# A change to a kernel

A Trainium2 kernel in raw Bass. Each change is traced through the code before it is run; then its result is given, and at the end why.

## The inputs

From the reference program:

~~~python
D_MODEL = 1024
BATCH = 1
SEQ = 1024
DEPTH = 1
CHUNK = 64
HEAD_DIM = 64
RMS_EPS = 1e-6
NEG_INF = -1e30
A_HEADS = 8
A_KV_HEADS = 2
A_GROUP = A_HEADS // A_KV_HEADS
A_WINDOW = 128
A_WIN_CHUNKS = A_WINDOW // CHUNK
A_WIDTH = A_HEADS * HEAD_DIM
B_HEADS = 4
B_VDIM = 2 * HEAD_DIM
B_WIDTH = B_HEADS * B_VDIM
B_QBLOCK = 128
MIX_WIDTH = A_WIDTH + B_WIDTH
A_Q_COLS = A_HEADS * HEAD_DIM
A_K_COLS = A_KV_HEADS * HEAD_DIM
A_V_COLS = A_KV_HEADS * HEAD_DIM
A_G_COLS = A_WIDTH
B_Q_COLS = B_HEADS * 2 * HEAD_DIM
B_K_COLS = B_HEADS * 2 * HEAD_DIM
B_V_COLS = B_WIDTH
B_G_COLS = B_WIDTH
IN_WIDTH = A_Q_COLS + A_K_COLS + A_V_COLS + A_G_COLS + B_Q_COLS + B_K_COLS + B_V_COLS + B_G_COLS
kernel_name = "hybrid_swa_sink_diffattn_alibi_sandwich"
_drawn_inputs = setup_inputs
def setup_inputs(seed: int = 0) -> dict:
    key = jax.random.key(seed)
    ks = jax.random.split(key, 12)
    f32 = jnp.float32
    return {
        "x": jax.random.normal(ks[0], (BATCH, SEQ, D_MODEL), f32),
        "w_in": jax.random.normal(ks[1], (DEPTH, D_MODEL, IN_WIDTH), f32) * D_MODEL ** -0.5,
        "w_out": jax.random.normal(ks[2], (DEPTH, MIX_WIDTH, D_MODEL), f32) * MIX_WIDTH ** -0.5,
        "pre_norm_g": 1.0 + 0.05 * jax.random.normal(ks[3], (DEPTH, D_MODEL), f32),
        "post_norm_g": 1.0 + 0.05 * jax.random.normal(ks[4], (DEPTH, D_MODEL), f32),
        "sinks": 0.5 * jax.random.normal(ks[5], (DEPTH, A_HEADS), f32),
        "lambda_q1": 0.1 * jax.random.normal(ks[6], (DEPTH, HEAD_DIM), f32),
        "lambda_k1": 0.1 * jax.random.normal(ks[7], (DEPTH, HEAD_DIM), f32),
        "lambda_q2": 0.1 * jax.random.normal(ks[8], (DEPTH, HEAD_DIM), f32),
        "lambda_k2": 0.1 * jax.random.normal(ks[9], (DEPTH, HEAD_DIM), f32),
        "subln_g": 1.0 + 0.05 * jax.random.normal(ks[10], (DEPTH, B_VDIM), f32),
    }
def setup_inputs(seed=0):
    import zlib
    import numpy as np
    out = dict(_drawn_inputs(seed))
    spreads = {}
    factors = {'sinks': 8.0, 'lambda_q1': 3.073, 'lambda_k2': 8.0}
    for name, (base, spread) in spreads.items():
        noise = np.random.default_rng([zlib.crc32(name.encode()), seed]).standard_normal(out[name].shape)
        drawn = base * np.exp(spread * noise) if base else spread * noise
        out[name] = __import__('jax').numpy.asarray(drawn.astype(out[name].dtype))
    for name, factor in factors.items():
        out[name] = (out[name] * factor).astype(out[name].dtype)
    return out
~~~

## The kernel

This version passes the check below. Parts that the changes do not touch are left out, as marked.

~~~python
import math
import concourse.bass as bass
from concourse import mybir
P = 128
SEQ, D_MODEL = 1024, 1024
CHUNK, HEAD_DIM = 64, 64
EPS = 1e-6
MASKED = -1e30
A_HEADS, A_KV = 8, 2
A_PAIRS = A_HEADS // A_KV
A_WIDTH = A_HEADS * HEAD_DIM
B_HEADS, B_WIDTH = 4, 512
TILES = SEQ // P
KT = D_MODEL // P
CHUNKS = SEQ // CHUNK
STEPS_A = CHUNKS // 2
HALF = 512
LAMBDA_INIT = 0.8 - 0.6 * math.exp(-0.3 * 0)
SCALE = 1.0 / math.sqrt(HEAD_DIM)
AQ, AK = 0, A_WIDTH
AV = AK + A_KV * HEAD_DIM
AG = AV + A_KV * HEAD_DIM
BQ = AG + A_WIDTH
BK = BQ + B_WIDTH
BV = BK + B_WIDTH
BG = BV + B_WIDTH
V_WIDTH = B_WIDTH + A_KV * HEAD_DIM
VG = V_WIDTH // 2
UNITS = [("qB", 0), ("kB", 0), ("qB", 1), ("kA", 0), ("kB", 1), ("qB", 2), ("qA", 0), ("kB", 2),
         ("qA", 1), ("qA", 2), ("qA", 3), ("qB", 3), ("kB", 3), ("gB", 0), ("gB", 1), ("gB", 2),
         ("gA", 0), ("gA", 1), ("gA", 2), ("gA", 3), ("gB", 3)]
NU = len(UNITS)
GATES = [n for n, (kind, _) in enumerate(UNITS) if kind in ("gA", "gB")]
PLAIN = [n for n, (kind, _) in enumerate(UNITS) if kind in ("qA", "kA")]
STACKED = [n for n, (kind, _) in enumerate(UNITS) if kind in ("qB", "kB")]
B_ORDER = [0, 2, 1, 3]
PASSES = 3
LOWS = 4
PIECES = 6
KP = KT * PASSES // PIECES
RAW, SPLIT = 2, 3
WARM_UP = 8
K_MAJOR = 7
V_BANKS = 4
HIGH_AGAIN = [[], [], [], [0, 1], [2, 3], [4], [5, 6], [7]]
Y_PARTS = 3
OUT_FROM = 2 * PIECES * (NU - 2) + PIECES
FIRST_PIECES = 24
B_UNITS = B_HEADS * TILES
PIECES_BESIDE = ([9, 4, 3, 4, 4, 5, 3, 7] + [5, 5, 2, 3, 6, 5, 2, 8] + [5, 5, 3, 4, 3, 5, 3, 6]
                 + [6, 6, 6, 6, 6, 5, 5, 5]
                 + [4, 7, 7, 6, 3, 6, 5, 5] + [6, 1, 5])
SCORES_FIRST = {1, 2, 3, 10, 11, 17, 18, 37}
PIECE_BETWEEN = {16, 36, 37}
OUT_EVERY = 2
def slope_a(h):
    return 2.0 ** (-8.0 * (h + 1) / A_HEADS)
def slope_b(h):
    return 2.0 ** (-8.0 * (h + 1) / B_HEADS)
def make_schedule():
    steps, later, held = [], [], []
    pieces = [(n, half, p) for n in range(NU) for half in range(2) for p in range(PIECES)]
    at = 0
    def take(count):
        nonlocal at
        for n, half, p in pieces[at:at + count]:
            if half == 0 and p == 0 and n + 2 < NU:
                steps.append(("split", n + 2))
            steps.append(("project", n, half, p))
            if half == 0 and p < LOWS and n + 2 < NU:
                steps.append(("low", n + 2, p))
            if p < PIECES - 1:
                continue
            kind, head = UNITS[n]
            if kind == "kB" and head and ("b_scores", head * TILES - 1) not in steps:
                held.append((n, half))
            else:
                store(n, half)
        at = min(at + count, len(pieces))
    def store(n, half):
        steps.append(("store", n, half))
        if n not in PLAIN:
            later.append(("gate" if n in GATES else "store_low", n, half))
    def vector_parts():
        steps.extend(later)
        later.clear()
    order = [("b", u) for u in range(3 * TILES)] + [("a", p) for p in range(STEPS_A)]
    order += [("b", u) for u in range(3 * TILES, B_UNITS)]
    place = {unit: n for n, unit in enumerate(order)}
    turns = {}
    for unit, n in place.items():
        turns.setdefault(n + 1, []).insert(0, unit)
    steps += [("split", 0), ("split", 1)]
    take(FIRST_PIECES)
    vector_parts()
    for slot in range(len(order) + 3):
        kind, now = order[slot] if slot < len(order) else (None, None)
        count = PIECES_BESIDE[slot]
        last = order[slot - 1] if 0 < slot <= len(order) else (None, None)
        if last[0] == "b" and last[1] != 3 * TILES:
            steps.append(("b_mix", last[1]))
        before = order[slot - 2] if 2 <= slot < len(order) + 2 else (None, 0)
        finishing = before[0] == "b" and before[1] % 4 == 3
        if finishing:
            steps.append(("b_finish", before[1] // 4))
        if last[0] == "a":
            steps.append(("a_weights", 2 * last[1] + 1))
        turning = sorted(turns.get(slot, []))
        first = [("b_transpose", unit, 0) if which == "b" else ("a_transpose", 2 * unit)
                 for which, unit in turning[:1]]
        if kind == "b":
            assert {("kB", now // TILES), ("qB", now // TILES)} <= set(UNITS[:at // (2 * PIECES)])
            first.append(("b_scores", now))
        elif kind == "a":
            first.append(("a_scores", now))
        if slot in SCORES_FIRST:
            first.reverse()
        steps += first[:1]
        if slot in PIECE_BETWEEN and len(first) == 2:
            take(1)
            count -= 1
        steps += first[1:]
        vector_parts()
        for n, (which, unit) in enumerate(turning):
            if n:
                steps.append(("b_transpose", unit, 0))
            if which == "b" and unit % TILES >= 4:
                if n or kind is None:
                    take(1)
# ... lines 130 to 141 left out
                    steps.append(("a_exp", 2 * now))
                steps.append(("a_transpose", 2 * unit + 1))
            now_taken = 2 if which == "a" else 1 + finishing
            take(now_taken)
            count -= now_taken
            if which == "a" and kind == "b":
                steps.append(("b_mix", now))
            if kind == "a":
                if which == "b":
                    steps.append(("a_exp", 2 * now))
                steps += [("a_exp", 2 * now + 1), ("a_weights", 2 * now), ("a_scale", 2 * now)]
            steps.append((f"{which}_values", unit))
            if which == "b" and unit % 4 == 3:
                steps.append(("b_square", unit // 4))
        if kind == "b" and not turning:
            steps.append(("b_exp", now))
        if kind == "a":
            steps.append(("a_scale", 2 * now + 1))
        take(1)
        count -= 1
        if kind != "a":
            vector_parts()
        if finishing:
            steps.append(("b_finish_transpose", before[1] // 4))
        take(max(0, count))
    last = (NU - 1) * 2 * PIECES
    outs = list(range(KT))
    while at < len(pieces):
        take(1)
        vector_parts()
        if outs and at >= OUT_FROM and at % OUT_EVERY == 0:
            steps.append(("split_out", outs.pop(0)))
        if at == last + PIECES + 1:
            steps += [("y_split", 0), ("y_split", 1)]
    steps += [("split_out", k) for k in outs]
    for t in range(TILES):
        if t + 2 < TILES:
            steps.append(("y_split", t + 2))
        steps += [("out_project", t, 0), ("out_project", t, 1), ("post", t)]
    return steps
SCHEDULE = make_schedule()
def hybrid_layer(nc, x, xT, w_in, w_out, g_columns, post_norm_g, sinks, lambda_q1, lambda_k1,
                 lambda_q2, lambda_k2, subln_g, out):
    F32, F32R = mybir.dt.float32, mybir.dt.float32r
    ALU, ACT = mybir.AluOpType, mybir.ActivationFunctionType
    base = (nc.sbuf_base + 31) // 32 * 32
    KB = 1024
    def place(name, at_kb, shape, dtype=F32):
        return nc.alloc_sbuf_tensor_at(name, shape, dtype, offset=base + int(at_kb * KB))
# ... lines 191 to 213 left out
    on_b = place("on_b", 201.75, [P, 4, P])
    gate = place("gate", 203.75, [P, HALF])
    junk = place("junk", 205.75, [P, P])
# ... lines 217 to 225 left out
    ones = place("ones", 119.5, [P, P])
    wo_hi = place("wo_hi", 96, [P, KT, D_MODEL], F32R)
    wo_lo = place("wo_lo", 128, [P, KT, D_MODEL], F32R)
    wo_raw = place("wo_raw", 128, [P, KT, D_MODEL])
    post_g = place("post_g", 201.75, [P, D_MODEL])
    x_res = place("x_res", 76, [P, 2, D_MODEL])
    y_out = place("y_out", 88, [P, 2, D_MODEL])
    taken = [0]
    def column(width):
        taken[0] += width
        assert taken[0] <= 392
        return small[:, taken[0] - width:taken[0]]
    g_column = column(KT)
    x_scale = column(TILES)
    min_b = column(2 * B_UNITS)
    sum_b = column(2 * B_UNITS)
    x_mean = sum_b[:, 0:TILES]
    inv_b = column(2 * B_UNITS)
    mix_b = column(B_UNITS)
    square_b = column(4)
    mean_b = column(4)
    rms_b = column(4)
    scale_b = column(4)
    min_a = column(4 * A_PAIRS)
    sum_a = column(4 * A_PAIRS)
    sink_arg = column(4 * A_PAIRS)
    sink_w = column(4 * A_PAIRS)
    total_a = column(4 * A_PAIRS)
    inv_a = column(4 * A_PAIRS)
    neg_half = column(TILES)
    sink_in = column(A_HEADS)
    neg_sink = column(A_PAIRS)
    neg_slope = column(A_PAIRS)
    q_scale = column(A_PAIRS)
    sub_g = column(1)
    out_g = column(1)
    lam_dot = column(2)
    lam_exp = column(2)
    lam_dif = column(1)
    neg_lam = column(1)
    y_square = square_b
    y_mean = mean_b
    y_scale = rms_b
    scores = nc.alloc_psum_tensor("scores", [P, 2048], F32)
    proj = nc.alloc_psum_tensor("proj", [P, 2, HALF], F32)
    banks = nc.alloc_psum_tensor("banks", [P, 1024], F32)
    turned = banks[:, 0:512]
    mixed = banks[:, 512:1024]
    x_sums = mixed[:, VG:VG + TILES]
    scale_rows = banks
    def sem(name):
        return nc.alloc_semaphore(name)
# ... lines 278 to 311 left out
    wv_hi_late = sem("wv_hi_late")
    wv_lo_late = sem("wv_lo_late")
    v_projected = sem("v_projected")
    v_stored = sem("v_stored")
    w_hi_ready = sem("w_hi_ready")
    w_lo_ready = sem("w_lo_ready")
    projected = sem("projected")
    plain_stored = sem("plain_stored")
    stack_hi = sem("stack_hi")
    stack_lo = sem("stack_lo")
    tanh_done = sem("tanh_done")
    gate_done = sem("gate_done")
    gated = sem("gated")
    b_scored = sem("b_scored")
    b_biased = sem("b_biased")
    b_exped = sem("b_exped")
    b_inverted = sem("b_inverted")
    b_ratio = sem("b_ratio")
    b_mixed = sem("b_mixed")
    b_valued = sem("b_valued")
    b_squared = sem("b_squared")
    b_meaned = sem("b_meaned")
    b_rooted = sem("b_rooted")
    b_scaled = sem("b_scaled")
    turned_full = sem("turned_full")
    turned_read = sem("turned_read")
    mixed_read = sem("mixed_read")
    a_scored = sem("a_scored")
    a_biased = sem("a_biased")
    a_sinked = sem("a_sinked")
    a_exped = sem("a_exped")
    a_summed = sem("a_summed")
    a_inverted = sem("a_inverted")
    a_weighted = sem("a_weighted")
    a_valued = sem("a_valued")
    wo_hi_ready = sem("wo_hi_ready")
    wo_lo_ready = sem("wo_lo_ready")
    y_hi_ready = sem("y_hi_ready")
    y_lo_ready = sem("y_lo_ready")
    out_projected = sem("out_projected")
    y_squared = sem("y_squared")
    y_meaned = sem("y_meaned")
    y_rooted = sem("y_rooted")
    y_weighted = sem("y_weighted")
    y_added = sem("y_added")
    def by_chunk(tokens):
        return tokens.rearrange("p (c q) -> p c q", q=CHUNK)
    def a_half(j, half):
        return qT_A[:, j // 2, half * CHUNKS // 2:(half + 1) * CHUNKS // 2, j % 2, :]
    def a_scores_at(c, j):
        return 1024 * (c // 2 % 2) + 512 * (j // 2) + 2 * P * (c % 2) + P * (j % 2)
    def a_weights_of(c):
        return a_weights[c // 2 % 2][:, c % 2]
    def y_parts(t, to):
        tokens = slice(P * t, P * t + P)
        a_parts = [(to[:, 2 * r:2 * r + 2, tokens].rearrange("p s (c q) -> p s c q", q=CHUNK),
                    qT_A[:, r, 2 * t:2 * t + 2].rearrange("p c s q -> p s c q")) for r in range(2)]
        return a_parts + [(to[:, A_PAIRS:KT, tokens], out_B[:, :, tokens])]
    def token_parts(k):
        return [slice(0, HALF), slice(HALF, SEQ)] if k < 2 else [slice(0, SEQ)]
    def part_count(k, part=None):
        before = sum(len(token_parts(m)) for m in range(k))
        return before + (len(token_parts(k)) if part is None else part + 1)
    def v_bank(n):
        if n < 4:
            return scores[:, HALF * n:HALF * n + VG]
        if n < 6:
            return proj[:, n - 4, 0:VG]
        if n < TILES:
            return (mixed if n < K_MAJOR else turned)[:, 0:VG]
        bank = n % V_BANKS
        return scores[:, HALF * bank:HALF * bank + VG]
    def wait_v_bank(engine, n):
        earlier = n - TILES if n < TILES + V_BANKS else n - V_BANKS
        engine.wait_ge(v_stored, earlier + 1)
    def halves_done(kind, index, half):
        return 2 * UNITS.index((kind, index)) + half + 1
    def plain_count(kind, index, half):
        return 2 * PLAIN.index(UNITS.index((kind, index))) + half + 1
    def stack_count(n, half):
        parts = [2 if UNITS[m][0] == "qB" else 4 for m in STACKED]
        at = STACKED.index(n)
        return 2 * sum(parts[:at]) + parts[at] * (half + 1)
    turned_users = [s for s in SCHEDULE
                    if s[0] in ("b_transpose", "b_finish_transpose", "a_transpose")]
    def turned_count(*step):
        return turned_users.index(step) + 1
    mixed_users = [s for s in SCHEDULE if s[0] == "a_values" or s[0] == "b_values" and s[1] % 4 == 3]
    def mixed_before(step):
        at = SCHEDULE.index(step)
        return sum(SCHEDULE.index(s) < at for s in mixed_users)
    def mixed_parts(u, r):
        parts = [1 + (v % TILES >= TILES // 2) for v in range(u + 1)]
        return sum(parts[:u]) + min(r + 1, parts[u])
    def gate_count(n, half):
        return 2 * GATES.index(n) + half + 1
    def proj_user(n, half):
        return 2 * TILES + 2 * n + half
    def wait_proj_free(engine, filling):
        before = filling - 2
# ... lines 412 to 419 left out
        elif n in STACKED:
# ... lines 421 to 424 left out
    def unit_columns(n):
        kind, i = UNITS[n]
        if kind == "kA":
            return [(AK, P)]
        if kind in ("qA", "gA"):
            first = (AQ if kind == "qA" else AG) + HEAD_DIM * i
            return [(first, HEAD_DIM), (first + A_PAIRS * HEAD_DIM, HEAD_DIM)]
        return [({"qB": BQ, "kB": BK, "gB": BG}[kind] + P * i, P)]
    def out_rows(k):
        if k < A_PAIRS:
            return [(HEAD_DIM * k, HEAD_DIM), (HEAD_DIM * (k + A_PAIRS), HEAD_DIM)]
        return [(A_WIDTH + P * B_ORDER[k - A_PAIRS], P)]
    def load_count(n):
        return sum(16 * len(unit_columns(m)) for m in range(n % RAW, n + 1, RAW))
    v_runs = [(BV + VG, B_WIDTH - VG, 0), (AV, P, B_WIDTH - VG)]
    x_slabs = xT.rearrange("(k p) t -> p k t", p=P)
    with nc.Block() as block:
        @block.sync
        def _(sp):
# ... lines 444 to 451 left out
            def load_small():
                sp.dma_start(sink_in, sinks[0:1, :].to_broadcast([P, A_HEADS])).then_inc(small_loaded, 16)
                sp.dma_start(sub_g, subln_g.rearrange("a e -> e a")).then_inc(small_loaded, 16)
                for v, vector in enumerate((lambda_q1, lambda_k1, lambda_q2, lambda_k2)):
                    sp.dma_start(lam_in[:, v, 0:HEAD_DIM],
                                 vector[0:1, :].to_broadcast([P, HEAD_DIM])).then_inc(small_loaded, 16)
            def load_w(n):
                if n >= RAW:
                    sp.wait_ge(w_hi_ready, n - RAW + 1)
                    sp.wait_ge(w_lo_ready, LOWS * (n - RAW + 1))
                to = 0
                for first, count in unit_columns(n):
                    sp.dma_start(w_raw[:, n % RAW, :, to:to + count],
                                 w_cols[:, :, first:first + count]).then_inc(w_loaded[n % RAW], 16)
                    to += count
            def load_wo(k):
                to = 0
                for first, count in out_rows(k):
                    sp.dma_start(wo_raw[to:to + count, k, :],
                                 w_out[0, first:first + count, :]).then_inc(wo_loaded[k], 16)
                    to += count
# ... lines 473 to 481 left out
            for n in range(2, NU):
                load_w(n)
            sp.wait_ge(turned_full, len(turned_users))
            for k in range(KT):
                load_wo(k)
            sp.wait_ge(projected, 2 * NU)
            sp.wait_ge(gated, 2 * len(GATES))
            sp.dma_start(post_g[:, :],
                         post_norm_g[0:1, :].to_broadcast([P, D_MODEL])).then_inc(post_g_loaded, 16)
            for t in range(TILES):
                if t >= 2:
# ... lines 493 to 497 left out
        def _(pool):
            def low_weights(n, part):
                k = slice(part * KT // LOWS, (part + 1) * KT // LOWS)
                pool.wait_ge(w_hi_ready, n + 1)
                nc.gpsimd.tensor_tensor(w_lo[:, n % SPLIT, k], w_raw[:, n % RAW, k],
                                        w_hi[:, n % SPLIT, k].bitcast(F32), ALU.subtract).then_inc(w_lo_ready, 1)
            def root(out_, in_, width, done):
                nc.gpsimd.tensor_tensor(out_, in_, neg_half[:, 0:width], ALU.pow).then_inc(done, 1)
            nc.gpsimd.memset(ones[:, :], 1.0).then_inc(ones_made, 1)
            nc.gpsimd.memset(neg_half, -0.5).then_inc(half_made, 1)
            nc.gpsimd.memset(ident[:, :], 0.0).then_inc(ident_made, 1)
            pool.wait_ge(ident_made, 1)
            nc.gpsimd.affine_select(out=ident[:, :], in_=ident[:, :], compare_op=ALU.not_equal, fill=1.0,
                                    base=0, pattern=[[-1, P]], channel_multiplier=1).then_inc(ident_made, 1)
            nc.gpsimd.iota(dist_b[:, :], [[-1, SEQ]], base=SEQ - P, channel_multiplier=1,
                           allow_small_or_imprecise_dtypes=True).then_inc(dist_made, 1)
            nc.gpsimd.iota(dist_a[:, 1, :], [[-1, P]], base=CHUNK, channel_multiplier=1,
                           allow_small_or_imprecise_dtypes=True).then_inc(dist_made, 1)
            pool.wait_ge(half_made, 1)
            for part in range(KT // 2):
                if part == 2:
                    pool.wait_ge(x_meaned, 1)
                    root(x_scale, x_mean, TILES, x_scaled)
                k = slice(2 * part, 2 * part + 2)
                pool.wait_ge(wv_hi_late, part + 1)
                nc.gpsimd.tensor_tensor(wv_lo[:, 1, k], wv_raw[:, 1, k], wv_hi[:, 1, k].bitcast(F32),
                                        ALU.subtract).then_inc(wv_lo_late, 1)
            for n in (0, 1):
                for part in range(LOWS):
                    low_weights(n, part)
            for step, *i in SCHEDULE:
                if step == "low":
                    low_weights(*i)
                elif step == "b_square":
                    f = i[0]
                    pool.wait_ge(b_squared, 4 * f + 4)
                    nc.gpsimd.tensor_scalar(mean_b, square_b, 1.0 / P, EPS, ALU.mult,
                                            ALU.add).then_inc(b_meaned, 1)
                    pool.wait_ge(b_meaned, f + 1)
                    if f:
                        pool.wait_ge(b_scaled, f)
                    root(rms_b, mean_b, 4, b_rooted)
                elif step == "a_scale":
                    c = i[0]
                    pool.wait_ge(a_inverted, c + 1)
                    w = a_weights_of(c)
                    r = inv_a[:, 4 * (c % 4):4 * (c % 4) + 4].unsqueeze(2).to_broadcast([P, A_PAIRS, P])
                    nc.gpsimd.tensor_tensor(w, w, r, ALU.mult).then_inc(a_weighted, 1)
                elif step == "post":
                    t = i[0]
                    pool.wait_ge(y_meaned, t + 1)
                    root(y_scale[:, t % 2:t % 2 + 1], y_mean[:, t % 2:t % 2 + 1], 1, y_rooted)
        @block.scalar
        def _(act):
            def high_x(k):
                for part, tokens in enumerate(token_parts(k)):
                    act.wait_ge(x_loaded[k + part if k == 0 else k + 1], 16)
                    nc.scalar.activation(hT_hi[:, k, tokens], x_all[:, k, tokens], ACT.Copy,
                                         scale=g_column[:, k:k + 1]).then_inc(h_hi_ready, 1)
            def square_x(k):
                if k >= 3:
                    act.wait_ge(squares_added, k - 2)
                to = squared[k % 2] if k else square_sum
                nc.scalar.activation(to[:, :], x_all[:, k, :], ACT.Square).then_inc(x_squared, 1)
            def store_v(n):
                g, t = divmod(n, TILES)
                act.wait_ge(v_projected, n + 1)
                nc.scalar.activation(v_sb[:, t, VG * g:VG * (g + 1)], v_bank(n), ACT.Copy,
                                     scale=x_scale[:, t:t + 1]).then_inc(v_stored, 1)
            def high_again(t):
                tokens = slice(P * t, P * t + P)
                act.wait_ge(x_normed, KT)
                act.wait_ge(v_projected, TILES + t + 1)
                nc.scalar.activation(hT_hi[:, :, tokens], x_all[:, :, tokens], ACT.Copy).then_inc(h_hi_again, 1)
            def high_weights(n):
                act.wait_ge(w_loaded[n % RAW], load_count(n))
                if n >= SPLIT:
                    act.wait_ge(projected, 2 * (n - SPLIT) + 2)
                nc.scalar.activation(w_hi[:, n % SPLIT], w_raw[:, n % RAW], ACT.Copy).then_inc(w_hi_ready, 1)
# ... lines 577 to 603 left out
            for step, *i in SCHEDULE:
                if step == "split" and i[0] >= 2:
                    high_weights(i[0])
                elif step == "split_out":
                    k = i[0]
                    act.wait_ge(wo_loaded[k], 16 * len(out_rows(k)))
                    act.wait_ge(turned_full, len(turned_users))
                    nc.scalar.activation(wo_hi[:, k, :], wo_raw[:, k, :], ACT.Copy).then_inc(wo_hi_ready, 1)
                elif step == "store":
# ... lines 613 to 617 left out
                    if kind == "qB":
                        for m in range(2):
                            own = slice(HEAD_DIM * m, HEAD_DIM * (m + 1))
                            nc.scalar.activation(q_stack[head][m][own, tokens], source[own, :], ACT.Copy,
                                                 scale=SCALE / slope_b(head)).then_inc(stack_hi, 1)
                    elif kind == "kB":
                        if head:
# ... lines 625 to 633 left out
                    elif kind == "qA":
                        act.wait_ge(slopes_made, 4 * A_PAIRS)
                        nc.scalar.activation(a_half(head, half), by_chunk(source), ACT.Copy,
                                             scale=q_scale[:, head:head + 1]).then_inc(plain_stored, 1)
                    else:
                        g = gate_count(n, half) - 1
                        if g:
                            act.wait_ge(gated, g)
                        nc.scalar.activation(gate[:, :], source, ACT.Tanh, scale=0.5).then_inc(tanh_done, 1)
                elif step == "b_exp":
                    u = i[0]
                    keys = P * (u % TILES + 1)
                    for m in range(2):
                        w = weights_1[:, 0:keys] if m else weights_0[:, u % 2, 0:keys]
                        act.wait_ge(b_biased, 2 * u + m + 1)
                        nc.scalar.activation(w, w, ACT.Exp, scale=-1.0, bias=min_b[:, 2 * u + m:2 * u + m + 1],
                                             accum_out=sum_b[:, 2 * u + m:2 * u + m + 1]).then_inc(b_exped, 1)
                elif step == "b_transpose":
                    u, r = i
                    blocks = min(4, u % TILES + 1 - 4 * r)
                    if u:
                        act.wait_ge(b_valued, u)
                    if u == 3 * TILES:
                        act.wait_ge(a_valued, STEPS_A)
                    act.wait_ge(turned_full, turned_count("b_transpose", u, r))
                    nc.scalar.activation(weightsT[:, 4 * r:4 * r + blocks, :],
                                         turned[:, 0:P * blocks].rearrange("p (b q) -> p b q", q=P),
                                         ACT.Copy).then_inc(turned_read, 1)
                elif step == "b_square":
                    f = i[0]
                    act.wait_ge(b_valued, 4 * f + 4)
                    if f:
                        act.wait_ge(b_meaned, f)
                    for j in range(4):
                        u = 4 * f + j
                        if 4 * f + j:
                            act.wait_ge(b_squared, 4 * f + j)
                        nc.scalar.activation(junk[:, :], mixed[:, P * j:P * j + P], ACT.Square,
                                             scale=inv_b[:, 2 * u:2 * u + 1],
                                             accum_out=square_b[:, j:j + 1]).then_inc(b_squared, 1)
                elif step == "b_finish_transpose":
                    f = i[0]
                    act.wait_ge(turned_full, turned_count("b_finish_transpose", f))
                    act.wait_ge(consts_made, 5)
                    tokens = slice(HALF * (f % 2), HALF * (f % 2) + HALF)
                    nc.scalar.activation(out_B[:, B_ORDER.index(f // 2), tokens], turned[:, :],
                                         ACT.Copy, scale=out_g).then_inc(turned_read, 1)
                elif step == "a_exp":
                    c = i[0]
                    s = 4 * (c % 4)
                    for j in range(A_PAIRS):
                        w = a_weights_of(c)[:, j, :]
                        act.wait_ge(a_biased, 4 * c + j + 1)
                        nc.scalar.activation(w, w, ACT.Exp, scale=-1.0, bias=min_a[:, s + j:s + j + 1],
                                             accum_out=sum_a[:, s + j:s + j + 1]).then_inc(a_exped, 1)
                    act.wait_ge(a_sinked, c + 1)
                    nc.scalar.activation(sink_w[:, s:s + 4], sink_arg[:, s:s + 4], ACT.Exp).then_inc(a_exped, 1)
                elif step == "a_transpose":
                    c = i[0]
                    if c >= 2:
                        act.wait_ge(a_valued, c // 2)
                    else:
                        act.wait_ge(b_valued, 3 * TILES)
                    act.wait_ge(turned_full, turned_count("a_transpose", c))
                    nc.scalar.activation(a_weightsT[:, c % 2], turned[:, :].rearrange("p (j q) -> p j q", q=P),
                                         ACT.Copy).then_inc(turned_read, 1)
# ... lines 700 to 707 left out
                elif step == "out_project":
# ... lines 709 to 716 left out
                    nc.scalar.activation(turned, scores[:, at:at + HALF], ACT.Square, scale=D_MODEL ** -0.5,
                                         accum_out=y_square[:, s:s + 1]).then_inc(y_squared, 1)
                elif step == "post":
                    t = i[0]
# ... lines 721 to 726 left out
        def _(dve):
            def low_x(k):
                for part, tokens in enumerate(token_parts(k)):
                    dve.wait_ge(h_hi_ready, part_count(k, part))
                    nc.vector.scalar_tensor_tensor(hT_lo[:, k, tokens], x_all[:, k, tokens], g_column[:, k:k + 1],
                                                   hT_hi[:, k, tokens].bitcast(F32), ALU.mult,
                                                   ALU.subtract).then_inc(h_lo_ready, 1)
            def low_wv(k):
                if k:
                    dve.wait_ge(wv_hi_ready, k)
                else:
                    dve.wait_ge(wv_first, 1)
                nc.vector.tensor_tensor(wv_lo[:, 0, k], wv_raw[:, 0, k], wv_hi[:, 0, k].bitcast(F32),
                                        ALU.subtract).then_inc(wv_lo_ready, 1)
            def add_squares(k):
                dve.wait_ge(x_squared, k + 1)
                if k > 1:
                    dve.wait_ge(squares_added, k - 1)
                nc.vector.tensor_tensor(square_sum[:, :], square_sum[:, :], squared[k % 2][:, :],
                                        ALU.add).then_inc(squares_added, 1)
            def constants():
                dve.wait_ge(small_loaded, 16 * 6)
                for d in range(2):
                    a, b = (lam_in[:, v, 0:HEAD_DIM] for v in (2 * d, 2 * d + 1))
                    nc.vector.tensor_tensor_reduce(out=junk[:, HEAD_DIM * d:HEAD_DIM * (d + 1)], in0=a, in1=b,
                                                   scale=1.0, scalar=0.0, op0=ALU.mult, op1=ALU.add,
                                                   accum_out=lam_dot[:, d:d + 1]).then_inc(consts_made, 1)
                for side, part in enumerate((slice(0, CHUNK), slice(CHUNK, P))):
                    nc.vector.tensor_scalar(neg_sink[part, :], sink_in[part, side::2], -1.0, None,
                                            ALU.mult).then_inc(consts_made, 1)
                nc.vector.tensor_scalar(out_g, sub_g, 0.5 * (1.0 - LAMBDA_INIT), None,
                                        ALU.mult).then_inc(consts_made, 1)
                for j in range(A_PAIRS):
                    for side, part in enumerate((slice(0, CHUNK), slice(CHUNK, P))):
# ... lines 761 to 768 left out
                for d in (dist_b[:, :], dist_a[:, 1, :]):
                    nc.vector.scalar_tensor_tensor(d, d, -1.0, d, ALU.mult, ALU.min).then_inc(dist_ready, 1)
                dve.wait_ge(dist_ready, 3)
                nc.vector.memset(dist_b[0:CHUNK, SEQ - CHUNK:SEQ], MASKED).then_inc(dist_ready, 1)
                nc.vector.tensor_copy(dist_a[:, 0, CHUNK:P], dist_a[:, 1, CHUNK:P]).then_inc(dist_ready, 1)
                nc.vector.memset(dist_a[:, 0, 0:CHUNK], MASKED).then_inc(dist_ready, 1)
            def make_lambda():
                dve.wait_ge(lam_exped, 1)
                nc.vector.tensor_tensor(lam_dif, lam_exp[:, 1:2], lam_exp[:, 0:1],
                                        ALU.subtract).then_inc(consts_made, 1)
                dve.wait_ge(consts_made, 6)
                nc.vector.tensor_scalar(neg_lam, lam_dif, LAMBDA_INIT, None, ALU.subtract).then_inc(consts_made, 1)
# ... lines 781 to 790 left out
            dve.wait_ge(x_summed, 1)
            nc.vector.tensor_scalar(x_mean, x_sums, 1.0 / D_MODEL, EPS, ALU.mult, ALU.add).then_inc(x_meaned, 1)
            dve.wait_ge(x_scaled, 1)
            for t in range(TILES):
                nc.vector.tensor_scalar(diagonals[:, P * t:P * t + P], ident[:, :], x_scale[:, t:t + 1], None,
                                        ALU.mult).then_inc(diagonals_made, 1)
            constants()
            dve.wait_ge(scale_spread, 2)
            for k in range(KT):
                nc.vector.scalar_tensor_tensor(x_all[:, k, :], x_all[:, k, :], g_column[:, k:k + 1],
                                               scale_rows[:, :], ALU.mult, ALU.mult).then_inc(x_normed, 1)
            for t in range(TILES):
                tokens = slice(P * t, P * t + P)
# ... lines 804 to 811 left out
            for step, *i in SCHEDULE:
                if step == "store_low":
# ... lines 814 to 818 left out
                    for m in range(2):
                        own = slice(HEAD_DIM * m, HEAD_DIM * (m + 1))
                        other = slice(HEAD_DIM * (1 - m), HEAD_DIM * (2 - m))
                        if kind == "qB":
                            q = q_stack[head][m]
                            nc.vector.scalar_tensor_tensor(
                                q[other, tokens], source[own, :], SCALE / slope_b(head), q[own, tokens].bitcast(F32),
                                ALU.mult, ALU.subtract).then_inc(stack_lo, 1)
                        else:
                            for part in (own, other):
# ... lines 829 to 831 left out
                elif step == "gate":
# ... lines 833 to 839 left out
                    nc.vector.scalar_tensor_tensor(gate[:, :], gate[:, :], 1.0, source,
                                                   ALU.add, ALU.mult).then_inc(gate_done, 1)
                    dve.wait_ge(gate_done, g + 1)
                    if kind == "gB":
                        dve.wait_ge(turned_read, turned_count("b_finish_transpose", 2 * head + half))
                    else:
                        dve.wait_ge(mixed_read, mixed_users.index(("a_values", STEPS_A - 1)) + 1)
                    nc.vector.tensor_tensor(o, by_chunk(gate[:, :]), o, ALU.mult).then_inc(gated, 1)
                elif step == "split_out":
                    k = i[0]
# ... lines 850 to 852 left out
                elif step == "b_mix":
# ... lines 854 to 856 left out
                    pair = slice(2 * u, 2 * u + 2)
                    nc.vector.reciprocal(inv_b[:, pair], sum_b[:, pair]).then_inc(b_inverted, 1)
                    dve.wait_ge(b_inverted, u + 1)
                    nc.vector.tensor_scalar(mix_b[:, u:u + 1], sum_b[:, 2 * u:2 * u + 1],
                                            inv_b[:, 2 * u + 1:2 * u + 2], neg_lam, ALU.mult,
                                            ALU.mult).then_inc(b_ratio, 1)
                    dve.wait_ge(b_ratio, u + 1)
                    for first in range(0, keys, HALF):
                        part = slice(first, min(first + HALF, keys))
                        w0, w1 = weights_0[:, u % 2, part], weights_1[:, part]
                        nc.vector.scalar_tensor_tensor(w0, w1, mix_b[:, u:u + 1], w0, ALU.mult,
                                                       ALU.add).then_inc(b_mixed, 1)
                elif step == "b_scores":
                    u = i[0]
                    keys = P * (u % TILES + 1)
                    if u >= 2:
                        dve.wait_ge(turned_full, turned_count("b_transpose", u - 2, ((u - 2) % TILES) // 4))
                    if u:
                        dve.wait_ge(b_mixed, mixed_parts(u - 1, 1))
                    if u == 3 * TILES:
                        dve.wait_ge(turned_full, turned_count("a_transpose", CHUNKS - 3))
                    if u == 3 * TILES + 1:
                        dve.wait_ge(turned_full, turned_count("a_transpose", CHUNKS - 1))
                    for m in range(2):
                        dve.wait_ge(b_scored, 2 * u + m + 1)
                        nc.vector.tensor_tensor_reduce(
                            out=weights_1[:, 0:keys] if m else weights_0[:, u % 2, 0:keys],
                            in0=scores[:, 1024 * m:1024 * m + keys],
                            in1=dist_b[:, SEQ - keys:SEQ], scale=-slope_b(u // TILES), scalar=-MASKED,
                            op0=ALU.add, op1=ALU.min,
                            accum_out=min_b[:, 2 * u + m:2 * u + m + 1]).then_inc(b_biased, 1)
                elif step == "b_finish":
                    f = i[0]
                    dve.wait_ge(b_rooted, f + 1)
                    inv_0 = inv_b[:, 8 * f:8 * f + 8].rearrange("p (u m) -> p u m", m=2)[:, :, 0]
                    nc.vector.tensor_tensor(scale_b, rms_b, inv_0, ALU.mult).then_inc(b_scaled, 1)
                    dve.wait_ge(b_scaled, f + 1)
                    if f:
                        dve.wait_ge(turned_full, turned_count("b_finish_transpose", f - 1))
                    nc.vector.tensor_tensor(on_b[:, :, :], mixed.rearrange("p (u e) -> p u e", e=P),
                                            scale_b.unsqueeze(2).to_broadcast([P, 4, P]),
                                            ALU.mult).then_inc(mixed_read, 1)
                elif step == "a_scores":
                    p = i[0]
                    if p == 0:
                        dve.wait_ge(slopes_made, 4 * A_PAIRS)
                        dve.wait_ge(b_mixed, mixed_parts(3 * TILES - 1, 1))
                    elif p == 1:
                        dve.wait_ge(turned_full, turned_count("b_transpose", 3 * TILES - 1, 1))
                    else:
                        dve.wait_ge(turned_full, turned_count("a_transpose", 2 * p - 3))
                    dve.wait_ge(a_scored, p + 1)
                    for c in (2 * p, 2 * p + 1):
                        s = 4 * (c % 4)
                        for j in range(A_PAIRS):
                            nc.vector.tensor_tensor_reduce(
                                out=a_weights_of(c)[:, j, :],
                                in0=scores[:, a_scores_at(c, j):a_scores_at(c, j) + P],
                                in1=dist_a[:, min(c, 1), :], scale=neg_slope[:, j:j + 1],
                                scalar=neg_sink[:, j:j + 1], op0=ALU.add, op1=ALU.min,
                                accum_out=min_a[:, s + j:s + j + 1]).then_inc(a_biased, 1)
                        dve.wait_ge(a_biased, 4 * c + 4)
                        nc.vector.tensor_tensor(sink_arg[:, s:s + 4], min_a[:, s:s + 4], neg_sink,
                                                ALU.subtract).then_inc(a_sinked, 1)
                elif step == "a_weights":
# ... lines 922 to 924 left out
                    nc.vector.tensor_tensor(total_a[:, s:s + 4], sum_a[:, s:s + 4], sink_w[:, s:s + 4],
                                            ALU.add).then_inc(a_summed, 1)
                    dve.wait_ge(a_summed, c + 1)
                    nc.vector.reciprocal(inv_a[:, s:s + 4], total_a[:, s:s + 4]).then_inc(a_inverted, 1)
                elif step == "a_values":
                    p = i[0]
                    dve.wait_ge(a_valued, p + 1)
                    nc.vector.tensor_scalar(qT_A[:, :, 2 * p:2 * p + 2].rearrange("p r c s q -> p r c (s q)"),
                                            mixed.rearrange("p (c r x) -> p r c x", c=2, r=2),
                                            0.5, None, ALU.mult).then_inc(mixed_read, 1)
                elif step == "y_split":
                    t = i[0]
# ... lines 937 to 940 left out
                elif step == "post":
# ... lines 942 to 947 left out
                    for half in range(2):
# ... lines 949 to 951 left out
                        if half:
                            nc.vector.scalar_tensor_tensor(
                                y_mean[:, t % 2:t % 2 + 1], y_square[:, s:s + 1], EPS, y_square[:, s + 1:s + 2],
                                ALU.add, ALU.add).then_inc(y_meaned, 1)
                        nc.vector.tensor_tensor(y_out[:, t % 2, cols], scores[:, at:at + HALF], post_g[:, cols],
                                                ALU.mult).then_inc(y_weighted, 1)
                    dve.wait_ge(y_weighted, 2 * t + 2)
                    dve.wait_ge(res_loaded[t % 2], 16 * (t // 2 + 1))
                    dve.wait_ge(y_rooted, t + 1)
                    for half in range(2):
                        cols = slice(HALF * half, HALF * half + HALF)
                        nc.vector.scalar_tensor_tensor(y_out[:, t % 2, cols], y_out[:, t % 2, cols],
                                                       y_scale[:, t % 2:t % 2 + 1], x_res[:, t % 2, cols],
                                                       ALU.mult, ALU.add).then_inc(y_added, 1)
        @block.tensor
        def _(pe):
            V_PASSES = ((hT_hi, wv_hi), (hT_lo, wv_hi), (hT_hi, wv_lo))
            def project_v(n, k, p):
                g, t = divmod(n, TILES)
                h, w = V_PASSES[p]
                return nc.tensor.matmul(v_bank(n), h[:, k, P * t:P * t + P], w[:, g, k, :],
                                        start=(k == 0 and p == 0), stop=(k == KT - 1 and p == PASSES - 1))
# ... lines 974 to 1021 left out
            for step, *i in SCHEDULE:
# ... lines 1023 to 1043 left out
                elif step == "b_scores":
                    u = i[0]
                    head, block_ = divmod(u, TILES)
                    keys = P * (block_ + 1)
                    pe.wait_ge(stack_lo, max(stack_count(UNITS.index((kind, head)), block_ // 4)
                                             for kind in ("qB", "kB")))
                    if u == 3 * TILES:
# ... lines 1051 to 1064 left out
                elif step == "b_transpose":
                    u, r = i
                    pe.wait_ge(b_mixed, mixed_parts(u, r))
                    if u or r:
                        pe.wait_ge(turned_read, turned_count("b_transpose", u, r) - 1)
                    for b in range(4 * r, min(4 * r + 4, u % TILES + 1)):
                        last = nc.tensor.transpose(turned[:, P * (b - 4 * r):P * (b - 4 * r) + P],
                                                   weights_0[:, u % 2, P * b:P * b + P], ident[:, :])
                    last.then_inc(turned_full, 1)
                elif step == "b_values":
                    u = i[0]
                    head, blocks = u // TILES, u % TILES + 1
                    pe.wait_ge(turned_read, turned_count("b_transpose", u, (blocks - 1) // 4))
                    if u % 4 == 0 and mixed_before((step, *i)):
                        pe.wait_ge(mixed_read, mixed_before((step, *i)))
                    for b in range(blocks):
                        last = nc.tensor.matmul(mixed[:, P * (u % 4):P * (u % 4) + P], weightsT[:, b, :],
# ... lines 1082 to 1147 left out
INPUTS = ["x", "xT", "w_in", "w_out", "g_columns", "post_norm_g", "sinks", "lambda_q1", "lambda_k1",
          "lambda_q2", "lambda_k2", "subln_g"]
def kernel(**inputs):
# ... lines 1151 to 1158 left out
    args = [nc.dram_tensor(name, a.shape, mybir.dt.from_np(a.dtype), kind="ExternalInput").ap()
            for name, a in arrays.items()]
    out = nc.dram_tensor("out", (1, SEQ, D_MODEL), mybir.dt.float32, kind="ExternalOutput").ap()
# ... lines 1162 to 1165 left out
~~~

## The check

Each version is built for the chip and then run in the instruction-level simulator with its race detector on. The run must end, and the outputs must be finite and agree with the reference within bounds. A version can fail by a data race, a semaphore race, a deadlock, NaN or inf, wrong values, a read of memory that it has not written, or a refusal by the build. The simulator fills memory that was never written with NaN and refuses most reads of bytes that still belong to an earlier tile.

## Change 1, to the kernel above

~~~diff
--- before.py
+++ after.py
@@ -81,9 +81,9 @@
         steps.append(("store", n, half))
         if n not in PLAIN:
             later.append(("gate" if n in GATES else "store_low", n, half))
-    def vector_parts():
-        steps.extend(later)
-        later.clear()
+    def vector_parts(*kinds):
+        steps.extend(part for part in later if not kinds or part[0] in kinds)
+        later[:] = [part for part in later if kinds and part[0] not in kinds]
     order = [("b", u) for u in range(3 * TILES)] + [("a", p) for p in range(STEPS_A)]
     order += [("b", u) for u in range(3 * TILES, B_UNITS)]
     place = {unit: n for n, unit in enumerate(order)}
@@ -101,6 +101,10 @@
             steps.append(("b_mix", last[1]))
         before = order[slot - 2] if 2 <= slot < len(order) + 2 else (None, 0)
         finishing = before[0] == "b" and before[1] % 4 == 3
+        if finishing:
+            steps.append(("b_root", before[1] // 4))
+        if kind != "a":
+            vector_parts("gate")
         if finishing:
             steps.append(("b_finish", before[1] // 4))
         if last[0] == "a":
@@ -160,7 +164,7 @@
         take(1)
         count -= 1
         if kind != "a":
-            vector_parts()
+            vector_parts("store_low")
         if finishing:
             steps.append(("b_finish_transpose", before[1] // 4))
         take(max(0, count))
@@ -244,8 +248,8 @@
     mix_b = column(B_UNITS)
     square_b = column(4)
     mean_b = column(4)
+    floor_b = column(4)
     rms_b = column(4)
-    scale_b = column(4)
     min_a = column(4 * A_PAIRS)
     sum_a = column(4 * A_PAIRS)
     sink_arg = column(4 * A_PAIRS)
@@ -330,9 +334,10 @@
     b_mixed = sem("b_mixed")
     b_valued = sem("b_valued")
     b_squared = sem("b_squared")
+    b_summed = sem("b_summed")
+    b_floored = sem("b_floored")
     b_meaned = sem("b_meaned")
     b_rooted = sem("b_rooted")
-    b_scaled = sem("b_scaled")
     turned_full = sem("turned_full")
     turned_read = sem("turned_read")
     mixed_read = sem("mixed_read")
@@ -528,14 +533,11 @@
             for step, *i in SCHEDULE:
                 if step == "low":
                     low_weights(*i)
-                elif step == "b_square":
+                elif step == "b_root":
                     f = i[0]
-                    pool.wait_ge(b_squared, 4 * f + 4)
-                    nc.gpsimd.tensor_scalar(mean_b, square_b, 1.0 / P, EPS, ALU.mult,
-                                            ALU.add).then_inc(b_meaned, 1)
                     pool.wait_ge(b_meaned, f + 1)
                     if f:
-                        pool.wait_ge(b_scaled, f)
+                        pool.wait_ge(mixed_read, mixed_users.index(("b_values", 4 * f - 1)) + 1)
                     root(rms_b, mean_b, 4, b_rooted)
                 elif step == "a_scale":
                     c = i[0]
@@ -663,14 +665,9 @@
                     f = i[0]
                     act.wait_ge(b_valued, 4 * f + 4)
                     if f:
-                        act.wait_ge(b_meaned, f)
-                    for j in range(4):
-                        u = 4 * f + j
-                        if 4 * f + j:
-                            act.wait_ge(b_squared, 4 * f + j)
-                        nc.scalar.activation(junk[:, :], mixed[:, P * j:P * j + P], ACT.Square,
-                                             scale=inv_b[:, 2 * u:2 * u + 1],
-                                             accum_out=square_b[:, j:j + 1]).then_inc(b_squared, 1)
+                        act.wait_ge(turned_full, turned_count("b_finish_transpose", f - 1))
+                    nc.scalar.activation(on_b[:, :, :], mixed.rearrange("p (u e) -> p u e", e=P),
+                                         ACT.Square).then_inc(b_squared, 1)
                 elif step == "b_finish_transpose":
                     f = i[0]
                     act.wait_ge(turned_full, turned_count("b_finish_transpose", f))
@@ -885,16 +882,25 @@
                             in1=dist_b[:, SEQ - keys:SEQ], scale=-slope_b(u // TILES), scalar=-MASKED,
                             op0=ALU.add, op1=ALU.min,
                             accum_out=min_b[:, 2 * u + m:2 * u + m + 1]).then_inc(b_biased, 1)
+                elif step == "b_root":
+                    f = i[0]
+                    sum_0 = sum_b[:, 8 * f:8 * f + 8].rearrange("p (u m) -> p u m", m=2)[:, :, 0]
+                    dve.wait_ge(b_squared, f + 1)
+                    if f:
+                        dve.wait_ge(b_rooted, f)
+                    nc.vector.tensor_reduce(square_b, on_b[:, :, :], mybir.AxisListType.X,
+                                            ALU.add).then_inc(b_summed, 1)
+                    nc.vector.scalar_tensor_tensor(floor_b, sum_0, EPS, sum_0, ALU.mult,
+                                                   ALU.mult).then_inc(b_floored, 1)
+                    dve.wait_ge(b_summed, f + 1)
+                    dve.wait_ge(b_floored, f + 1)
+                    nc.vector.scalar_tensor_tensor(mean_b, square_b, 1.0 / P, floor_b, ALU.mult,
+                                                   ALU.add).then_inc(b_meaned, 1)
                 elif step == "b_finish":
                     f = i[0]
                     dve.wait_ge(b_rooted, f + 1)
-                    inv_0 = inv_b[:, 8 * f:8 * f + 8].rearrange("p (u m) -> p u m", m=2)[:, :, 0]
-                    nc.vector.tensor_tensor(scale_b, rms_b, inv_0, ALU.mult).then_inc(b_scaled, 1)
-                    dve.wait_ge(b_scaled, f + 1)
-                    if f:
-                        dve.wait_ge(turned_full, turned_count("b_finish_transpose", f - 1))
                     nc.vector.tensor_tensor(on_b[:, :, :], mixed.rearrange("p (u e) -> p u e", e=P),
-                                            scale_b.unsqueeze(2).to_broadcast([P, 4, P]),
+                                            rms_b.unsqueeze(2).to_broadcast([P, 4, P]),
                                             ALU.mult).then_inc(mixed_read, 1)
                 elif step == "a_scores":
                     p = i[0]
~~~

### Trace

1. Hunks in order.
 - `vector_parts(*kinds)`: emits and removes only the named kinds from `later`.
 - Slot head: new step `b_root`, then `vector_parts("gate")` when `kind != "a"`, both before `b_finish`.
 - Slot tail: `vector_parts("store_low")` replaces `vector_parts()`.
 - Columns: `scale_b` goes, `floor_b` (4 wide) comes.
 - Semaphores: `b_scaled` goes, `b_summed` and `b_floored` come.
 - Pool: `b_square` becomes `b_root` with only the root, waiting on `b_meaned` and `mixed_read`.
 - ACT `b_square`: one Square of all of `mixed` into `on_b`, one `b_squared` increment, waiting on `turned_full`.
 - DVE: new `b_root` (reduce into `square_b`, floor, `mean_b`); `b_finish` multiplies by `rms_b` directly.

2. `vector_parts`. With no arguments `not kinds` is true, so all is emitted, and the rebuilt list tests `kinds and ...`, which is false, so it empties. With `"gate"`, gates leave in order and the rest stay. The mid-slot call and the final loop still call it bare, so no part is lost.

3. Slots. `order` has b 0..23 at 0..23, a 0..7 at 24..31, b 24..31 at 32..39. Unit 4f+3 turns one slot after its own and finishes two after: f=0 at slot 5, f=5 at 25, f=6 at 37, f=7 at 41. So `b_square` f=0 is in slot 4 and `b_root` in slot 5; for f=7, slots 40 and 41. Slot 41 is below `len(order) + 2 = 42`, so the last root is emitted.

4. Could a gate moved ahead of `b_finish` wait for that very finish? A gB gate waits for `turned_count("b_finish_transpose", 2 * head + half)`. Piece totals: 24, then 63 after slot 7, 99 after 15, 133 after 23, 178 after 31, 221 after 39, 233 after 42. Unit 13 (gB 0) ends its halves at 162 and 168, slots 28 and 29; it needs f=0 and 1, finished at slots 5 and 9. gB 1 ends at 174 and 180, slots 31 and 32, needing f=2, 3. gB 2 ends at 186 and 192, slots 33 and 34, needing f=4, 5, finished at 21 and 25. gB 3 ends at 246 and 252, in the final loop, needing f=6, 7, finished at 37 and 41. Every needed finish is earlier in DVE order. gA gates wait for `a_values` 7, in slot 32; gA 0 first ends at 198, slot 35.

5. Could postponing a gate past the next `b_mix` and `b_root` close a cycle? Only gates stored between the mid call and the tail call move later. ACT's next gate store waits `gated`, and it is 6 pieces on. Between the mid call and `b_values` only about 1 to 3 pieces are taken, so that next store falls after `b_square` in ACT's order; with no turning, `b_exp` also precedes the tail pieces. The place of `b_exp` in a turning b slot is in left-out lines 130 to 141, which the diff does not alter. PE reuses the `proj` bank 6 pieces after the half ends, beyond this slot's `b_scores` and `b_values`. DVE's `b_mix` and `b_root` at the next head need only those earlier steps. No cycle appears.
 Tail gates now come earlier than before, at the head instead of mid-slot; the tanh they wait for is issued in the preceding slot. At slot 32 the gate for piece 174 moves ahead of `a_weights` 15; its tanh is in slot 31, so this is harmless.

6. Does a gate overtake a `store_low`? kB 3 ends at piece 156, slot 27, and is flushed by the bare call in slot 28. The first gate ends at 162. Stacked parts have gone before any gate exists, so `stack_lo` counts keep their order.

7. `on_b` as ACT's target. Write: `nc.scalar.activation(on_b[:, :, :], ..., ACT.Square)`. For f=1 it waits for `turned_full` at `b_finish_transpose` 0, whose PE reads followed DVE's `on_b` write. That DVE write followed reduce 0, awaited by `dve.wait_ge(b_summed, f + 1)`. DVE `b_finish` 1 dropped its own `turned_full` wait, but it follows `b_squared` 2, which ACT raised after that same wait. Its write also follows its own reduce, through `b_summed`. f=7 has the same chain. For f=0, the bytes at 201.75 KB may be shared with start-up buffers placed in left-out lines 191 to 225; the write is one slot earlier than the old first write and on ACT. Printed lines put it after `b_valued` 4, far behind most of start-up; the rest cannot be settled.

8. PSUM bank `mixed`. ACT reads 512 fp32, one bank, after `b_valued` 4f+4. DVE reads it in `b_finish` after `b_rooted`, hence after `b_meaned` and `b_squared`. PE refills after `mixed_read`. The Trainium skill's PSUM page makes even two readers of one bank and quadrant collide, so this order matters; it holds by `dve.wait_ge(b_rooted, f + 1)`.

9. Small columns. `mean_b` f=1: `dve.wait_ge(b_rooted, f)` orders it after Pool's read. `square_b` and `floor_b`: their last reader is the `mean_b` instruction f-1, whose `b_meaned` Pool awaited before `b_rooted`. `rms_b` f: Pool waits `mixed_users.index(("b_values", 4 * f - 1)) + 1`. For f=6 that is 6; DVE's sixth `mixed_read` is `b_finish` 5 in slot 25, ahead of `a_values` 0 later in that slot. For f=7, eight a-parts intervene and the b_values 27 entry is number 15; `b_finish` 6 gives the fifteenth. All increments are DVE's, so the count is unambiguous.

10. DVE read after write. The Trainium skill's VectorE page says the pipeline drain does not make this safe. `square_b` and `floor_b` are awaited by `b_summed` and `b_floored` at f+1; `mean_b` is read by Pool after `b_meaned`. `sum_0` needs units 4f to 4f+3 exponentiated: DVE's `b_mix` reads each such sum earlier, 4f+3 one slot before. Unit 24's `b_mix` is in slot 32, before slot 37.

11. Aliases at the end. `y_square = square_b` is now last read by DVE in `b_root` 7. ACT rewrites it in `out_project` 0, for tokens that depend on `y_split` and the gB 3 gates, behind `b_finish` 7. The ACT waits there are in left-out lines 709 to 716. Pool's first `y_scale` write waits `y_meaned`, raised after `b_finish` 7 and its awaited transpose.

12. Values. Old result: m·i·(mean((m·i)²)+eps)^-0.5 with i = 1/sum_0. New: m·(mean(m²)+eps·sum_0²)^-0.5. Multiplying the old radicand by sum_0² gives the new one, so they are equal. Exponentials are at most 1 and sums at most about 1024, so squares stay near 1e6 times modest factors; no overflow, and the floor term is positive.

13. Legality. The reduce takes [P,4,P] fp32 in SBUF along the free axis to [P,4]; `sum_0` has the stride form that `inv_0` had. `tensor_reduce` gets axis then op by position; no printed line shows that builder's argument order, so a small doubt stays. Columns are unchanged in total (4 for 4); one semaphore net is added. The diff leaves no printed user of `b_scaled`, `scale_b` or the old fourfold `b_squared` count.

14. Weighing. No printed line yields a race, cycle or wrong value. The riskiest access is ACT's Square into `on_b`, closed by `act.wait_ge(turned_full, turned_count("b_finish_transpose", f - 1))`. Residual risk lies in the unseen start-up aliases and the positional reduce arguments. The forecast is a pass.

Verdict before the run: it passes the check (chance of passing: 84 in 100).

### Result

The version deadlocked.

~~~text
DeadlockException: Deadlock detected!
simulate(): machine quiescent with 20 timeline(s) still parked — deadlock:
  core 0 I-175: parked on SemWait { wait: SyncWait { sync_type: semaphore, id: 166, ant_name: Some("w_lo_ready"), wait_mode: sem_ge_imm, wait_value: Some(56), wait_reg: None }, receive_overhead_ns: 0 }
  core 0 I-2044: parked on SemWait { wait: SyncWait { sync_type: semaphore, id: 185, ant_name: Some("b_rooted"), wait_mode: sem_ge_imm, wait_value: Some(6), wait_reg: None }, receive_overhead_ns: 7 }
  core 0 I-374: parked on SemWait { wait: SyncWait { sync_type: semaphore, id: 194, ant_name: Some("a_inverted"), wait_mode: sem_ge_imm, wait_value: Some(2), wait_reg: None }, receive_overhead_ns: 35 }
  core 0 I-4288: parked on SemWait { wait: SyncWait { sync_type: semaphore, id: 195, ant_name: Some("a_weighted"), wait_mode: sem_ge_imm, wait_value: Some(2), wait_reg: None }, receive_overhead_ns: 12 }
  core 0 I-987: parked on SemWait { wait: SyncWait { sync_type: semaphore, id: 190, ant_name: Some("a_biased"), wait_mode: sem_ge_imm, wait_value: Some(9), wait_reg: None }, receive_overhead_ns: 8 }
[cut]
~~~

## Trying a fix

Three printed lines form a cycle. `b_rooted` 6 is the wait of `b_finish` 5 on DVE in slot 25. `a_inverted` 2 is Pool's wait in `a_scale` 1, issued at the end of slot 24. `a_weighted` 2 concerns the same scale. Change 1 moved Pool's root from `b_square` 5, before `a_scale` 1, to `b_root` 5 at slot 25's head, behind it. DVE raises `a_inverted` 2 in `a_weights` 1, but the schedule appends that after `b_finish` 5. Thus Pool waits for DVE and DVE for Pool. The message is cut. A repair can issue `a_weights` 1 before `b_finish` 5; swapping the two blocks does this and keeps the later root. Its exponentials precede `b_square` 5 on ACT. No other slot has both blocks: f=6 and f=7 finish in slots 37 and 41, after b units.

~~~diff
--- before.py
+++ after.py
@@ -106,8 +106,8 @@
         if kind != "a":
             vector_parts("gate")
+        if last[0] == "a":
+            steps.append(("a_weights", 2 * last[1] + 1))
         if finishing:
             steps.append(("b_finish", before[1] // 4))
-        if last[0] == "a":
-            steps.append(("a_weights", 2 * last[1] + 1))
         turning = sorted(turns.get(slot, []))
         first = [("b_transpose", unit, 0) if which == "b" else ("a_transpose", 2 * unit)
~~~

In slot 25 DVE now raises `b_meaned` 6 and `a_inverted` 2 before it waits for `b_rooted` 6, so Pool can finish `a_scale` 1 and then the root. `b_finish` 5 still precedes `a_values` 0, so `mixed_read` counts stand, and slot 32 keeps its order. No space is added. The risk is a second fault past slot 25, in the postponed gates or the final aliases of `square_b` and `rms_b`; it looks small. Chance of passing: 88 in 100.

The patched version passed the check.

The cycle has two of the printed waits, not three: `b_rooted` 6 on DVE and `a_inverted` 2 on Pool. `a_weighted` 2 is only held up behind it, since the printed code raises that count in Pool's `a_scale` 1 and neither of the two engines in the cycle is parked on it.

The pass confirms that placing `a_weights` ahead of `b_finish` removes the cycle; it does not show the same on a chip, where the patched version was not run. The patch cures the fault. Only slot 25 changes its order, and all of change 1 stays. Given up is `b_finish` 5 running ahead of `a_weights` 1; Pool's root 5 still queues behind `a_scale` 1. That `a_weights` 1 needs no more than ACT's exponentials rests on left-out lines 922 to 924. No other printed slot needs mending.

## Why change 1 failed

The rule that decides the case is that each engine takes its steps in schedule order, so a wait also holds back every later step of that engine, whatever those steps wait for themselves. It comes from the code's `for step, *i in SCHEDULE` loops and their waits. Before the change Pool took the root under `b_square` 5, which slot 24 emits ahead of its second `a_scale`, so the root never stood behind a wait for DVE's next slot. The Trainium skill's hang guide lists unsatisfiable semaphore waits as a cause of hangs, so a chip would hang too (not run).

The trace in hindsight. Step 5's "No cycle appears" holds for the postponed gates, which the patched version keeps. But step 5 tested only those against ACT and PE, and never placed Pool's moved root in Pool's own order. No step wrote down slot 24's last `a_scale` beside slot 25's `b_root`, `b_finish`, `a_weights`.

Step 3 had f=5 in slot 25, and step 9 named "`b_finish` 5 in slot 25", but only to count `mixed_read`. Neither asked what Pool has queued ahead of `root(rms_b, mean_b, 4, b_rooted)`.

Step 14's "No printed line yields a race, cycle or wrong value" is false, and so is the forecast of a pass drawn from it: the printed `steps.append(("a_scale", 2 * now + 1))` and the `if last[0] == "a":` block after `b_finish` showed the cycle. The identity in step 12 holds, and the patched version's values passed the check.

To carry over. When a step moves to a later slot on one engine's queue, list that engine's waits now ahead of it and check whether their producers sit, directly or through another engine, behind a wait for the moved step; start with the slots where two phases meet, such as the first `a` part beside `b_finish` 5.
